# A change to a kernel

A Trainium2 kernel in Tile. Each change is traced through the code before it is run; then its result is given, and at the end why.

## The inputs

From the reference program:

~~~python
D_MODEL = 1024
BATCH = 1
SEQ = 1024
DEPTH = 1
CHUNK = 64
Q_BLOCK = 128
MIX_WIDTH = D_MODEL
RW_HEADS = 8
RW_HEAD_DIM = 64
RW_WIDTH = RW_HEADS * RW_HEAD_DIM
RW_DECAY_LORA = 64
RW_AAA_LORA = 64
RW_GATE_LORA = 128
RW_GN_EPS = 64e-5
MLA_HEADS = 4
MLA_NOPE_DIM = 64
MLA_ROPE_DIM = 32
MLA_V_DIM = 64
MLA_QK_DIM = MLA_NOPE_DIM + MLA_ROPE_DIM
MLA_Q_RANK = 256
MLA_KV_RANK = 128
MLA_WIDTH = MLA_HEADS * MLA_V_DIM
ROPE_THETA = 10000.0
SB_HEADS = 4
SB_HEAD_DIM = 64
SB_WIDTH = SB_HEADS * SB_HEAD_DIM
FFN_HIDDEN = -(-8 * D_MODEL // (3 * 256)) * 256
NORM_EPS = 1e-6
NEG_INF = -1e30
RW_SPLITS = (RW_WIDTH, RW_WIDTH, RW_WIDTH, RW_DECAY_LORA, RW_AAA_LORA, RW_GATE_LORA)
RW_COLS = sum(RW_SPLITS)
REST_SPLITS = (MLA_Q_RANK, MLA_KV_RANK, MLA_ROPE_DIM, SB_WIDTH, SB_WIDTH, SB_WIDTH)
IN_COLS = RW_COLS + sum(REST_SPLITS)
kernel_name = "hybrid_rwkv7_mla_stickbreak_trunk"
~~~

The reference program's inputs, by name, type and shape:

~~~text
x: float32 [1, 1024, 1024]
positions: int32 [1, 1024]
attn_norm_g: float32 [1, 1024]
w_in: float32 [1, 1024, 2976]
rw_shift_mu: float32 [1, 1792]
rw_w_up: float32 [1, 64, 512]
rw_w0: float32 [1, 512]
rw_a_up: float32 [1, 64, 512]
rw_a0: float32 [1, 512]
rw_g_up: float32 [1, 128, 512]
rw_k_k: float32 [1, 512]
rw_k_a: float32 [1, 512]
rw_r_k: float32 [1, 8, 64]
rw_ln_g: float32 [1, 512]
rw_ln_b: float32 [1, 512]
mla_cq_norm_g: float32 [1, 256]
mla_ckv_norm_g: float32 [1, 128]
mla_w_uq: float32 [1, 256, 384]
mla_w_ukv: float32 [1, 128, 512]
mla_q_norm_g: float32 [1, 96]
mla_k_norm_g: float32 [1, 96]
w_o: float32 [1, 1024, 1024]
ffn_norm_g: float32 [1, 1024]
ffn_w_gate: float32 [1, 1024, 2816]
ffn_w_up: float32 [1, 1024, 2816]
ffn_w_down: float32 [1, 2816, 1024]
~~~

## The kernel

This version passes the check below. Parts that the changes do not touch are left out, as marked.

~~~python
import math
from contextlib import ExitStack
import concourse.bass as bass
import concourse.tile as tile
from concourse import mybir
from concourse.masks import make_identity
from concourse._compat import with_exitstack
F32 = mybir.dt.float32
F32R = mybir.dt.float32r
BF16 = mybir.dt.bfloat16
I32 = mybir.dt.int32
AF = mybir.ActivationFunctionType
# ... lines 13 to 16 left out
P = 128
T = 1024
D = 1024
NT = T // P
ND = D // P
HALF = 512
L = 64
NCH = T // L
RWW = 512
RWH = 8
# ... lines 27 to 29 left out
C_CQ, C_CKV, C_KR, C_SQ, C_SK, C_SV = 1792, 2048, 2176, 2208, 2464, 2720
# ... lines 31 to 39 left out
def _two_pi_pieces(n, bits):
    out, rest, scale = [], 2 * math.pi, 2.0 ** (bits - 3)
    for _ in range(n):
# ... lines 43 to 48 left out
def trunk_kernel(ctx: ExitStack, tc: tile.TileContext, a: dict, out: bass.AP):
# ... lines 50 to 52 left out
    wp_cm = tc.tile_pool(name="wp", bufs=2, reuse_waits="tile")
    wp = wp_cm.__enter__()
    dr = ctx.enter_context(tc.tile_pool(name="dr", bufs=1, space=DRAM))
    psum = {}
    def psum_pool(name, **tags):
        if "cm" in psum:
            psum["cm"].__exit__(None, None, None)
        psum["cm"] = tc.tile_pool(name=name, bufs=1, space=PSUM, reuse_waits="tile")
        psum["pool"] = psum["cm"].__enter__()
        psum["tags"] = tags
    def bank(name, tag="b"):
        return psum["pool"].tile([P, HALF], F32, tag=tag, bufs=psum["tags"][tag], name=name)
    psum_pool("ps_a", b=8)
    def raw(ap):
        return ap.bitcast(F32)
# ... lines 68 to 70 left out
    def tt(eng, o, x, y, op):
        eng.tensor_tensor(o, x, y, op=op)
    use_ln_exp()
    bias_n = cp.tile([P, 6], F32, name="bias_n")
    ident = cp.tile([P, P], F32, name="ident")
    make_identity(nc, ident)
    for i, v in enumerate((1e-6, 1e-12, math.pi / 2, 1.0, 0.0)):
# ... lines 78 to 84 stand in the diff
    kr = cp.tile([P, NT, 32], F32, name="kr")
    vec = cp.tile([P, N_ROWS], F32, name="vec")
    omu = cp.tile([P, 14], F32, name="omu")
    oka = cp.tile([P, 4], F32, name="oka")
    nwa = cp.tile([P, 8], F32, name="nwa")
    def vcol(r):
        return vec[:, r : r + 1]
# ... lines 92 to 99 stand in the diff
    d_bv = dr.tile([4, P, T], F32, name="d_bv")
    d_sg = dr.tile([2, P, T], F32, name="d_sg")
    d_sq = dr.tile([4, P, T], F32, name="d_sq")
    d_sk = dr.tile([4, P, T], F32, name="d_sk")
    d_sv = dr.tile([4, T, P], F32, name="d_sv")
    d_mq = dr.tile([4, 2, 96, T], F32, name="d_mq")
    d_mk = dr.tile([4, 2, 96, T], F32, name="d_mk")
    d_mv = dr.tile([4, T, P], F32, name="d_mv")
    d_x1 = dr.tile([T, D], F32, name="d_x1")
    d_h = dr.tile([FFN, T], F32, name="d_h")
    def x8(name):
        return xp.tile([P, 4, HALF], F32R, tag="x8", bufs=8, name=name)
    def norm_transpose(pool, xt, gB, dsts, tb, tagp, bufs=2):
        xs = pool.tile([P, D], F32, tag="xs", bufs=bufs, name=f"xs{tagp}{tb}")
        ss = pool.tile([P, 2], F32, tag="ss", bufs=2, name=f"ss{tagp}{tb}")
        nc.scalar.activation(xs, xt, AF.Square, accum_out=ss[:, 0:1])
        nc.scalar.activation(ss[:, 1:2], ss[:, 0:1], AF.Ln, scale=1.0 / D, bias=EPS6)
        nc.scalar.activation(ss[:, 1:2], ss[:, 1:2], AF.Exp, scale=-0.5)
        nc.vector.scalar_tensor_tensor(xs, xt, ss[:, 1:2], gB, op0=ALU.mult, op1=ALU.mult)
        o = (tb % 4) * P
        for g in range(2):
            pp = bank(f"ptr{tagp}{tb}_{g}")
# ... lines 122 to 125 left out
            nc.scalar.activation(h[:, :, o : o + P], pv, AF.Copy)
            tt(nc.vector, l[:, :, o : o + P], pv, raw(h[:, :, o : o + P]), ALU.subtract)
    WMAX = 4 * 288
    def wtiles(name, n):
        r = wp.tile([P, WMAX], F32, tag="wr", bufs=3, name=f"wr_{name}")
        h = wp.tile([P, WMAX], F32R, tag="wh", bufs=2, name=f"wh_{name}")
        l = wp.tile([P, WMAX], F32R, tag="wl", bufs=2, name=f"wl_{name}")
        return r[:, 0:n], h[:, 0:n], l[:, 0:n]
    def wsplit(r, h, l):
        nc.scalar.activation(h, r, AF.Copy)
        tt(nc.gpsimd, l, r, raw(h), ALU.subtract)
# ... lines 137 to 149 left out
    def in_half(w, hf, name):
        o = bank(f"ip_{name}{hf}")
# ... lines 152 to 160 left out
        if name not in begun:
            begin_cols(c0, name)
        w, o = begun.pop(name)
        return [o, in_half(w, 1, name)]
    with tc.tile_pool(name="p0", bufs=2, reuse_waits="tile") as p0:
# ... lines 166 to 172 stand in the diff
        def row_vectors():
            rows = p0.tile([N_ROWS, P], F32, name="rows")
            for r0, n, nm in ((R_MU, 14, "rw_shift_mu"), (R_W0, 4, "rw_w0"), (R_A0, 4, "rw_a0"), (R_KK, 4, "rw_k_k"),
                              (R_KA, 4, "rw_k_a"), (R_LNG, 4, "rw_ln_g"), (R_LNB, 4, "rw_ln_b"), (R_CQ, 2, "mla_cq_norm_g"),
                              (R_CKV, 1, "mla_ckv_norm_g")):
                nc.gpsimd.dma_start(rows[r0 : r0 + n, :], a[nm].rearrange("o (r c) -> (o r) c", c=P))
            nc.gpsimd.dma_start(rows[R_RK : R_RK + 4, :], a["rw_r_k"].rearrange("o (r e) c -> (o r) (e c)", e=2))
            pt = bank("pt_vec")
            nc.tensor.transpose(pt[:, 0:N_ROWS], rows, ident[0:N_ROWS, 0:N_ROWS])
            nc.vector.tensor_copy(vec, pt[:, 0:N_ROWS])
            nc.vector.tensor_scalar(omu, vec[:, R_MU : R_MU + 14], -1.0, 1.0, op0=ALU.mult, op1=ALU.add)
            nc.vector.tensor_scalar(oka, vec[:, R_KA : R_KA + 4], -1.0, 1.0, op0=ALU.mult, op1=ALU.add)
            nc.vector.tensor_scalar_mul(nwa, vec[:, R_W0 : R_W0 + 8], -1.0)
        for tb in range(NT):
            norm_transpose(p0, xin[tb], gB, xT[tb // 4], tb, "a", 4)
# ... lines 188 to 201 left out
    def shifted(dst, os_, cb):
        for hf in range(2):
            o, d_ = os_[hf], dst[hf]
            nc.scalar.activation(d_, o, AF.Copy, scale=omu[:, cb : cb + 1])
            if hf == 0:
                nc.vector.tensor_scalar_mul(car[:, cb : cb + 1], o[:, HALF - 1 : HALF], vcol(R_MU + cb))
            else:
                tt(nc.vector, d_[:, 0:1], d_[:, 0:1], car[:, cb : cb + 1], ALU.add)
            nc.vector.scalar_tensor_tensor(d_[:, 1:HALF], o[:, 0 : HALF - 1], vcol(R_MU + cb), d_[:, 1:HALF],
                                           op0=ALU.mult, op1=ALU.add)
    sp_cm = tc.tile_pool(name="sp", bufs=1)
    sp = sp_cm.__enter__()
    def stg(name, dt=F32R):
        return sp.tile([P, T], dt, tag="stg", bufs=4, name=name)
# ... lines 216 to 228 left out
    def kv_rows(kvw, tb):
        o = bank(f"kv{tb}")
        hf, s_ = tb // 4, slice((tb % 4) * P, (tb % 4) * P + P)
# ... lines 232 to 234 left out
        nc.scalar.activation(kr[:, tb, :], o[:, 0:32], AF.Copy)
        vhl = rows_vhl(sp, f"svhl{tb}")
        ov = o[:, 32:288].rearrange("p (h d) -> p h d", h=4)
        nc.scalar.activation(vhl[:, :, 0, :], ov, AF.Copy)
        tt(nc.vector, vhl[:, :, 1, :], ov, raw(vhl[:, :, 0, :]), ALU.subtract)
        nc.sync.dma_start(d_sv[:, tb * P : (tb + 1) * P, :].rearrange("h t d -> t h d"), raw(vhl).rearrange("p h s d -> p h (s d)"))
    def sb_block(c0, dst, blk, nm):
        os_ = inproj_cols(c0 + blk * P, f"{nm}{blk}")
        h, l = stg(f"sth{nm}{blk}"), stg(f"stl{nm}{blk}")
        for hf in range(2):
            ts_ = slice(hf * HALF, (hf + 1) * HALF)
            nc.scalar.activation(h[:, ts_], os_[hf], AF.Copy)
            tt(nc.vector, l[:, ts_], os_[hf], raw(h[:, ts_]), ALU.subtract)
        for e in range(2):
            nc.sync.dma_start(dst[2 * blk + e, 0:64, :], raw(h)[e * 64 : e * 64 + 64, :])
            nc.sync.dma_start(dst[2 * blk + e, 64:128, :], raw(l)[e * 64 : e * 64 + 64, :])
    with tc.tile_pool(name="qa", bufs=1) as qa:
# ... lines 252 to 256 left out
        nc.vector.scalar_tensor_tensor(cent, onesblk, -1.0 / 64, ident, op0=ALU.mult, op1=ALU.add)
# ... lines 258 to 263 left out
        rst = qa.tile([P, 8, 65], F32, name="rst")
        nc.gpsimd.memset(rst, 1.0)
        nc.gpsimd.memset(rst[:, :, 0:1], 0.0)
        sge = [qa.tile([P, 8, 65], F32, name=f"sge{i}") for i in range(2)]
        for t_ in sge:
# ... lines 269 to 276 stand in the diff
        wah = qa.tile([P, T], F32R, name="wah")
        wal = qa.tile([P, T], F32R, name="wal")
        def h2(name, tag, bufs=1):
            return qa.tile([P, HALF], F32, tag=tag, bufs=bufs, name=name)
        def ch8(ap):
            return ap.rearrange("p (c t) -> p c t", t=L)
        def wdad():
# ... lines 284 to 286 left out
            for hf in range(2):
                ts_ = slice(hf * HALF, (hf + 1) * HALF)
                nc.scalar.activation(wa[hf][0:64, :], wa[hf][0:64, :], AF.Tanh)
                nc.scalar.activation(wah[:, ts_], wa[hf], AF.Copy)
                tt(nc.vector, wal[:, ts_], wa[hf], raw(wah[:, ts_]), ALU.subtract)
            use_ln_exp()
        def lora(pr, hf, e, name):
            o = bank(name)
            rs, cs, ts_ = slice(e * 64, e * 64 + 64), slice(pr * P, pr * P + P), slice(hf * HALF, (hf + 1) * HALF)
            mm3(o, lorh[rs, cs], lorl[rs, cs], wah[rs, ts_], wal[rs, ts_], True, True)
            return o
        KRV = [[None] * 3 for _ in range(4)]
# ... lines 299 to 303 left out
        tmp = {}
        def sigmoid3(dst, o, bias, t_):
            nc.scalar.activation(t_, o, AF.Exp, scale=-1.0, bias=bias)
            nc.scalar.activation(t_, t_, AF.Ln, bias=one_c)
            nc.scalar.activation(dst, ch8(t_) if len(dst.shape) == 3 else t_, AF.Exp, scale=-1.0)
        def s1(pr, hf):
            n = f"{pr}_{hf}"
# ... lines 311 to 317 left out
            av = h2(f"av{n}", "av", 2)
            sigmoid3(av, oa, nwa[:, 4 + pr : 5 + pr], av)
            cs = qa.tile([P, 8, 65], F32, tag="cs", name=f"cs{n}")
            nc.vector.tensor_tensor_scan(cs.rearrange("p c t -> p (c t)"), rst.rearrange("p c t -> p (c t)"),
                                         sg.rearrange("p c t -> p (c t)"), 0.0, op0=ALU.mult, op1=ALU.add)
            Pe = qa.tile([P, 8, 65], F32, tag="Pe", bufs=2, name=f"Pe{n}")
            nc.scalar.activation(Pe, cs, AF.Exp, scale=-KAPPA)
            iP = h2(f"iP{n}", "iP", 2)
            nc.scalar.activation(ch8(iP), cs[:, :, 1:65], AF.Exp, scale=KAPPA)
            nc.gpsimd.tensor_copy(plt[:, pr, hf * 8 : hf * 8 + 8], Pe[:, :, 64])
            tmp[n] = (sq, av, Pe, iP)
        def s2(pr, hf):
            n = f"{pr}_{hf}"
            sq, av, Pe, iP = tmp[n]
            k_, r_ = KRV[pr][0][hf], KRV[pr][1][hf]
            oss = bank(f"ss{n}")
# ... lines 334 to 339 left out
            AR = qa.tile([P, 8, 2, L], F32, tag="AR", bufs=2, name=f"AR{n}")
            BK = qa.tile([P, 8, 2, L], F32, tag="BK", bufs=2, name=f"BK{n}")
            nc.vector.scalar_tensor_tensor(AR[:, :, 0, :], ch8(kkn), -1.0, Pe[:, :, 0:64], op0=ALU.mult, op1=ALU.mult)
            tt(nc.gpsimd, AR[:, :, 1, :], ch8(r_), Pe[:, :, 1:65], ALU.mult)
            tt(nc.vector, kkn, kkn, av, ALU.mult)
            tt(nc.vector, BK[:, :, 0, :], ch8(kkn), ch8(iP), ALU.mult)
            nc.vector.tensor_scalar(av, av, vcol(R_KA + pr), oka[:, pr : pr + 1], op0=ALU.mult, op1=ALU.add)
            tt(nc.vector, av, av, k_, ALU.mult)
            tt(nc.vector, BK[:, :, 1, :], ch8(av), ch8(iP), ALU.mult)
            nc.vector.scalar_tensor_tensor(av, av, vcol(R_RK + pr), r_, op0=ALU.mult, op1=ALU.mult)
            for e in range(2):
                cs_, rows_ = slice(hf * 8, hf * 8 + 8), slice(e * 64, e * 64 + 64)
                nc.sync.dma_start(d_lt[cs_, 0:64, 2 * pr + e, 0:64].rearrange("c k t -> k c t"), AR[rows_, :, 0, :])
                nc.sync.dma_start(d_rx[cs_, 0:64, 2 * pr + e, :].rearrange("c k t -> k c t"), AR[rows_, :, 1, :])
            tmp[n] = (AR, BK, av)
        def s3(pr, hf):
            n = f"{pr}_{hf}"
            AR, BK, rk = tmp[n]
            v_ = KRV[pr][2][hf]
            for q in range(2):
                c0 = hf * 8 + q * 4
                for e in range(2):
                    rows_ = slice(e * 64, e * 64 + 64)
                    og = bank(f"g{n}_{e}{q}")
                    for c in range(4):
                        nc.tensor.matmul(og[:, c * P : (c + 1) * P], BK[rows_, q * 4 + c].rearrange("p a t -> p (a t)"),
                                         AR[rows_, q * 4 + c].rearrange("p a t -> p (a t)"), start=True, stop=True)
                    gs = qa.tile([P, 4, P], F32, tag="gs", bufs=2, name=f"gs{n}_{e}{q}")
                    tt(nc.vector, gs, og.rearrange("p (c t) -> p c t", c=4), gmask[:, None, :].to_broadcast([P, 4, P]), ALU.mult)
# ... lines 369 to 372 left out
            tt(nc.vector, BKv, BKv, plt[:, pr, hf * 8 : hf * 8 + 8][:, :, None].to_broadcast([P, 8, 2 * L]), ALU.mult)
            ov = bank(f"vt{n}")
            for j in range(4):
                nc.tensor.matmul(ov[:, j * P : (j + 1) * P], v_[:, j * P : (j + 1) * P], cent, start=True, stop=True)
            st = qa.tile([P, 4, P], F32, tag="st", bufs=2, name=f"vs{n}")
            nc.scalar.activation(st, ov.rearrange("p (c t) -> p c t", c=4), AF.Copy)
            nc.sync.dma_start(d_v[hf * HALF : (hf + 1) * HALF, pr * P : (pr + 1) * P].rearrange("(j s) d -> s j d", s=P), st)
            ob = bank(f"bo{n}")
# ... lines 381 to 383 left out
            for q in range(2):
                c0 = hf * 8 + q * 4
                ot = bank(f"bkt{n}_{q}")
                for c in range(4):
                    nc.tensor.transpose(ot[:, c * P : (c + 1) * P], BKv[:, q * 4 + c], ident)
                st = qa.tile([P, 4, P], F32, tag="st", bufs=2, name=f"bks{n}_{q}")
                nc.scalar.activation(st, ot.rearrange("p (c t) -> p c t", c=4), AF.Copy)
                nc.sync.dma_start(d_bk[c0 : c0 + 4, :, pr * P : (pr + 1) * P].rearrange("c s d -> s c d"), st)
# ... lines 392 to 398 stand in the diff
            posf = qa.tile([P, NT], F32, name="posf")
            nc.vector.tensor_copy(posf, posi)
            ang, kq = cosT, sinT
            tt(nc.vector, ang, posf[:, :, None].to_broadcast([P, NT, 16]), ivf[:, None, :].to_broadcast([P, NT, 16]), ALU.mult)
            MAGIC = 1.5 * 2.0 ** 23
            for pieces in (_two_pi_pieces(9, 3), _two_pi_pieces(2, 20)):
                nc.vector.tensor_scalar(kq, ang, 1.0 / (2 * math.pi), MAGIC, op0=ALU.mult, op1=ALU.add)
                nc.vector.tensor_scalar_add(kq, kq, -MAGIC)
                for c in pieces:
                    nc.vector.scalar_tensor_tensor(ang, kq, -c, ang, op0=ALU.mult, op1=ALU.add)
# ... lines 409 to 414 left out
        for pr in range(4):
# ... lines 416 to 429 left out
        for tb in range(4):
            kv_rows(kvw, tb)
        s3(3, 0)
        s2(3, 1)
        for tb in range(4, 8):
# ... lines 435 to 441 stand in the diff
        while us > 0:
            if side:
                c = next(side[0], None)
                if c is None:
                    side.pop()
# ... lines 447 to 452 left out
    def bg_inproj(c0, name, consume):
        wh, wl = in_weights(c0, name)
        for hf in range(2):
            o = bank(f"ip_{name}{hf}")
            for d in range(ND):
                mm3(o, wh[:, d, :], wl[:, d, :], xT[hf][0][d // 4][:, d % 4, :], xT[hf][1][d // 4][:, d % 4, :],
                    d == 0, d == ND - 1)
                if d < ND - 1:
                    yield 0.65
            consume(hf, o)
            yield 0.65
    def bg_sb(c0, dst, blk, nm):
        h, l = stg(f"sth{nm}{blk}"), stg(f"stl{nm}{blk}")
        def consume(hf, o):
            ts_ = slice(hf * HALF, (hf + 1) * HALF)
            nc.scalar.activation(h[:, ts_], o, AF.Copy)
            tt(nc.vector, l[:, ts_], o, raw(h[:, ts_]), ALU.subtract)
        yield from bg_inproj(c0 + blk * P, f"{nm}{blk}", consume)
        for e in range(2):
            nc.sync.dma_start(dst[2 * blk + e, 0:64, :], raw(h)[e * 64 : e * 64 + 64, :])
            nc.sync.dma_start(dst[2 * blk + e, 64:128, :], raw(l)[e * 64 : e * 64 + 64, :])
    HB = L // 2
# ... lines 475 to 477 left out
    left, fin = {}, {}
    def pool_left(key, name):
        left[key + "_cm"] = tc.tile_pool(name=name, bufs=1, reuse_waits="tile")
        left[key] = left[key + "_cm"].__enter__()
        return left[key]
    def pool_close(key):
        left[key + "_cm"].__exit__(None, None, None)
    qo = pool_left("qo", "qo")
    qb = pool_left("qb", "qb")
    TT = qi.tile([P, 2, HB, HB], F32, name="TT")
    XB = qi.tile([P, 2, HB, HB], F32, name="XB")
    zb = cp.tile([P, D], F32, tag="gB", name="zb")[0:HB, 0 : NCH * HB].rearrange("p (c t) -> p c t", t=HB)
    nc.gpsimd.memset(zb, 0.0)
    nc.gpsimd.memset(XB, 0.0)
    for b in range(2):
        for h in range(RWH):
            nc.sync.dma_start(TT[h * NCH : (h + 1) * NCH, b], d_a[h, :, b * HB : (b + 1) * HB, b * HB : (b + 1) * HB])
        nc.gpsimd.memset(XB[:, b].rearrange("p a b -> p (a b)")[:, 0 : HB * HB : HB + 1], 1.0)
    def inverse_steps(j0, j1):
        for j in range(j0, j1, -1):
            w = HB - j
            tms = [qi.tile([P, 256], F32, tag=f"TM{b}", bufs=1, name=f"TM{b}_{j}")[:, 0 : j * w].rearrange("p (a b) -> p a b", b=w)
                   for b in range(2)]
            for b in range(2):
                tt(nc.vector, tms[b], TT[:, b, 0:j, j][:, :, None].to_broadcast([P, j, w]),
                   XB[:, b, j, j:HB][:, None, :].to_broadcast([P, j, w]), ALU.mult)
            for b in range(2):
                tt(nc.vector, XB[:, b, 0:j, j:HB], XB[:, b, 0:j, j:HB], tms[b], ALU.add)
    def inverse_out():
# ... lines 507 to 509 left out
        for b in range(2):
            r0, r1 = b * HB, (b + 1) * HB
            for h in range(RWH):
                nc.sync.dma_start(d_rx[:, L + r0 : L + r1, h, r0:r1], XB[h * NCH : (h + 1) * NCH, b])
    for h in range(RWH):
        nc.sync.dma_start(d_rx[:, L + HB : 2 * L, h, 0:HB].rearrange("n a b -> a n b"), zb)
    hb = {(tag, g): qi.tile([P, NCH, HB], F32, name=f"{tag}{g}") for tag in ("a21", "x11", "x22", "mgr", "mgm") for g in range(2)}
    def hb_rows(tag, h):
        return hb[tag, h // 4][h % 4 * HB : (h % 4 + 1) * HB]
    def merge_loads():
        for h in range(RWH):
            nc.sync.dma_start(hb_rows("x11", h), d_x1t[h * NCH : (h + 1) * NCH].rearrange("n a b -> a n b"))
            nc.sync.dma_start(hb_rows("x22", h), d_rx[:, L + HB : 2 * L, h, HB:L].rearrange("n a b -> a n b"))
    def merge_a(h):
        a21, x11, r = (hb_rows(tag, h) for tag in ("a21", "x11", "mgr"))
        o = bank(f"mga{h}", "cu")
        for c in range(NCH):
            nc.tensor.matmul(o[0:HB, c * HB : (c + 1) * HB], a21[:, c, :], x11[:, c, :], start=True, stop=True)
# ... lines 528 to 538 stand in the diff
    ukvl = qb.tile([P, 512], F32R, name="ukvl")
    g32 = qb.tile([P, 2, 32], F32, name="g32")
    gcol = qb.tile([P, 2], F32, name="gcol")
    def mla_weights():
        uq = wp.tile([P, WMAX], F32, tag="wr", bufs=3, name="uq")[:, 0:768]
        nc.sync.dma_start(uq.rearrange("p (d c) -> p d c", d=2), a["mla_w_uq"][0].rearrange("(d p) c -> p d c", p=P))
        wsplit(uq, uqh.rearrange("p d c -> p (d c)"), uql.rearrange("p d c -> p (d c)"))
        ukv = wp.tile([P, WMAX], F32, tag="wr", bufs=3, name="ukv")[:, 0:512]
# ... lines 547 to 549 left out
        for i, nm in enumerate(("mla_q_norm_g", "mla_k_norm_g")):
            nc.sync.dma_start(g32[:, i, :], a[nm][0, 64:96].partition_broadcast(P))
            nc.sync.dma_start(gcol[0:64, i : i + 1], a[nm][:, 0:64].rearrange("o c -> c o"))
    lat = {}
    def bg_latent(c0, gr, name, i):
        if i == 0:
            h, l = stg(f"cth{name}"), stg(f"ctl{name}")
        else:
            h, l = (qb.tile([P, T], F32R, tag=f"lat{q}", bufs=1, name=f"ct{q}{name}") for q in range(2))
        s = qb.tile([P, T], F32, tag="cts", bufs=2, name=f"cts{name}")
        def consume(hf, o):
            ts_ = slice(hf * HALF, (hf + 1) * HALF)
            nc.scalar.activation(h[:, ts_], o, AF.Copy, scale=vcol(gr))
            nc.vector.scalar_tensor_tensor(l[:, ts_], o, vcol(gr), raw(h[:, ts_]), op0=ALU.mult, op1=ALU.subtract)
            nc.scalar.activation(s[:, ts_], o, AF.Square)
        yield from bg_inproj(c0, name, consume)
        lat[name] = (h, l, s)
    def latent_rstd(sqs, n, name):
        o = bank(f"lr{name}")
        for tb in range(NT):
# ... lines 570 to 575 left out
    def head_norm(X, gi, nm, q):
# ... lines 577 to 581 left out
        nc.vector.tensor_reduce(rs_, sq, op=ALU.add, axis=AX.X)
# ... lines 583 to 591 left out
        tt(nc.gpsimd, x1, tm[0], tm[1], ALU.subtract)
        tt(nc.gpsimd, x2, tm[2], tm[3], ALU.add)
    def head_out(X, gi, dst, nm, q, h0):
        o = bank(f"tq{nm}{q}{h0}")
# ... lines 596 to 601 left out
        nc.scalar.activation(t_[:, :, 0], ov, AF.Copy, scale=gcol[0:96, gi : gi + 1])
        nc.vector.scalar_tensor_tensor(t_[:, :, 1], ov, gcol[0:96, gi : gi + 1], raw(t_[:, :, 0]), op0=ALU.mult, op1=ALU.subtract)
        nc.sync.dma_start(dst[h0 : h0 + 2, :, :, q * NQ * P : (q + 1) * NQ * P].rearrange("h s d t -> d (h s) t"),
                          raw(t_).rearrange("p h s t -> p (h s) t"))
    def q_up(q):
        X = qb.tile([P, NQ, 4, 96], F32, tag="QK", bufs=2, name=f"Q{q}")
        for j in range(NQ):
            tb = q * NQ + j
            s_ = slice(tb * P, (tb + 1) * P)
            o = bank(f"uq{tb}")
            for i in range(2):
                ch, cl, _ = lat[f"cq{i}"]
                mm3(o[:, 0:384], ch[:, s_], cl[:, s_], uqh[:, i, :], uql[:, i, :], i == 0, i == 1)
            nc.scalar.activation(X[:, j].rearrange("p h d -> p (h d)"), o[:, 0:384], AF.Copy, scale=lat["rq"][:, tb : tb + 1])
        head_norm(X, 0, "q", q)
        return X
    def kv_up(q):
        X = qb.tile([P, NQ, 4, 96], F32, tag="QK", bufs=2, name=f"Kt{q}")
        ch, cl, _ = lat["ckv"]
        rk = lat["rkv"]
        for j in range(NQ):
            tb = q * NQ + j
            s_ = slice(tb * P, (tb + 1) * P)
            o = bank(f"ukv{tb}")
            mm3(o, ch[:, s_], cl[:, s_], ukvh, ukvl, True, True)
            ov = o.rearrange("p (h d) -> p h d", h=4)
            nc.scalar.activation(X[:, j, :, 0:64], ov[:, :, 0:64], AF.Copy, scale=rk[:, tb : tb + 1])
            nc.gpsimd.tensor_copy(X[:, j, :, 64:96], kr[:, tb, :][:, None, :].to_broadcast([P, 4, 32]))
            vhl = rows_vhl(qb, f"mvhl{tb}")
            nc.scalar.activation(vhl[:, :, 0, :], ov[:, :, 64:128], AF.Copy, scale=rk[:, tb : tb + 1])
            nc.vector.scalar_tensor_tensor(vhl[:, :, 1, :], ov[:, :, 64:128], rk[:, tb : tb + 1], raw(vhl[:, :, 0, :]),
                                           op0=ALU.mult, op1=ALU.subtract)
            nc.sync.dma_start(d_mv[:, tb * P : (tb + 1) * P, :].rearrange("h t d -> t h d"),
                              raw(vhl).rearrange("p h s d -> p h (s d)"))
# ... lines 636 to 638 left out
    def gd_in(hf, o):
        if hf == 0:
            g_ = qb.tile([P, T], F32, tag="cts", bufs=2, name="gds")
            gds.extend((g_[:, 0:HALF], g_[:, HALF:T]))
        nc.scalar.activation(gds[hf], o, AF.Copy, scale=omu[:, 13:14])
        if hf == 0:
            nc.vector.tensor_scalar_mul(car[:, 13:14], o[:, HALF - 1 : HALF], vcol(R_MU + 13))
        else:
            tt(nc.vector, gds[1][:, 0:1], gds[1][:, 0:1], car[:, 13:14], ALU.add)
        nc.vector.scalar_tensor_tensor(gds[hf][:, 1:HALF], o[:, 0 : HALF - 1], vcol(R_MU + 13), gds[hf][:, 1:HALF],
                                       op0=ALU.mult, op1=ALU.add)
    def gd_out():
        gdh, gdl = stg("gdh"), stg("gdl")
        for hf in range(2):
            ts_ = slice(hf * HALF, (hf + 1) * HALF)
# ... lines 654 to 657 left out
        nc.sync.dma_start(d_sg[0], raw(gdh))
        nc.sync.dma_start(d_sg[1], raw(gdl))
    def bg_project():
        yield from bg_sb(C_SK, d_sk, 0, "sk")
        mla_weights()
        for i in range(2):
            yield from bg_latent(C_CQ + i * P, R_CQ + i, f"cq{i}", i)
        latent_rstd([lat[f"cq{i}"][2] for i in range(2)], 256, "q")
        xs = []
        for q in range(2):
            xs.append(q_up(q))
            yield 2.0
        yield from bg_sb(C_SQ, d_sq, 1, "sq")
        for q in range(2):
            for h0 in (0, 2):
                head_out(xs[q], 0, d_mq, "q", q, h0)
                yield 0.45
            xs.append(q_up(q + 2))
            yield 2.0
        yield from bg_latent(C_CKV, R_CKV, "ckv", 1)
        for q in range(2, 4):
# ... lines 679 to 685 stand in the diff
        for q in range(2):
            xs.append(kv_up(q))
# ... lines 688 to 695 stand in the diff
            if q < 2:
                xs.append(kv_up(q + 2))
                yield 1.3
    mix = [[[None, None] for s in range(2)] for hf in range(2)]
    def background():
        yield from bg_project()
# ... lines 702 to 704 left out
        for g in (1, 0):
            for hf in range(2):
                for s in range(2):
                    mix[hf][s][g] = x8(f"mix{hf}{s}{g}")
        pool_left("qc", "qc")
        pool_left("qe", "qe")
        fin["cm"] = tc.tile_pool(name="qs", bufs=1, side="right", reuse_waits="tile")
        qs = fin["qs"] = fin["cm"].__enter__()
        gup = wp.tile([P, WMAX], F32, tag="wr", bufs=3, name="gup")[:, 0:RWW]
        nc.sync.dma_start(gup, a["rw_g_up"][0])
        fin["g"] = [qs.tile([P, RWW], F32R, name=f"gup{x}") for x in "hl"]
        wsplit(gup, *fin["g"])
        yield from bg_attend()
    def av_tasks(W, vt, j, name, dst, e):
        nb = 2 * j + 2
        st = {}
        def transposes(g):
            o = bank(f"wt{name}{g}")
            last = g == nb // 2 - 1
            for sb in range(2):
                for i in range(2):
                    if 2 * g + sb <= 2 * j + i:
                        nc.tensor.transpose(o[:, (sb * 2 + i) * P : (sb * 2 + i + 1) * P],
                                            W[i][:, (2 * g + sb) * P : (2 * g + sb + 1) * P], ident)
            wh = left["qc"].tile([P, HALF], F32R, tag="t2", bufs=5, name=f"wth{name}{g}")
            wl = left["qc"].tile([P, HALF], F32R, tag="t2", bufs=5, name=f"wtl{name}{g}")
            for lo, hi in (((0, 256), (384, 512)) if last else ((0, 512),)):
                nc.scalar.activation(wh[:, lo:hi], o[:, lo:hi], AF.Copy)
                tt(nc.vector, wl[:, lo:hi], o[:, lo:hi], raw(wh[:, lo:hi]), ALU.subtract)
            st[g] = (wh, wl)
            return 0.43
# ... lines 736 to 742 stand in the diff
            if last:
                nc.tensor.matmul(acc, v0, wh[:, 0:256], start=True, stop=False)
                nc.tensor.matmul(acc[:, P:256], v1, wh[:, 384:512], start=False, stop=False)
                nc.tensor.matmul(acc[:, P:256], v1, wl[:, 384:512], start=False, stop=False)
                nc.tensor.matmul(acc, v0, wl[:, 0:256], start=False, stop=g == 0)
            else:
                for v, lo in ((v0, 0), (v1, 256)):
                    nc.tensor.matmul(acc, v, wh[:, lo : lo + 256], start=False, stop=False)
                    nc.tensor.matmul(acc, v, wl[:, lo : lo + 256], start=False, stop=g == 0 and lo > 0)
            if g == 0:
                tmp = left["qc"].tile([64, 256], F32, tag="avt", bufs=2, name=f"avt{name}")
                nc.scalar.activation(tmp, acc[64:128, :], AF.Copy)
                tt(nc.vector, dst[e * 64 : e * 64 + 64, 2 * j * P : 2 * j * P + 256], acc[0:64, :], tmp, ALU.add)
            return 0.43
        gs_ = list(range(nb // 2 - 1, -1, -1))
        tasks = []
        for k, g in enumerate(gs_):
            tasks.append(lambda g=g: transposes(g))
            if k:
                tasks.append(lambda g=gs_[k - 1]: products(g))
        tasks.append(lambda: products(0))
        return tasks
    def mix_out(y, blk, j):
        hf, cs = j // 2, slice(j % 2 * 256, j % 2 * 256 + 256)
        h, l = mix[hf][0][1][:, blk, cs], mix[hf][1][1][:, blk, cs]
        ys = y[:, j * 256 : (j + 1) * 256]
        nc.scalar.activation(h, ys, AF.Copy)
        tt(nc.gpsimd, l, ys, raw(h), ALU.subtract)
    def big(name):
        return left["qe"].tile([P, T + 1], F32, tag="big", bufs=5, name=name)
    def spans(n):
        return [(k0, min(n, k0 + HALF)) for k0 in range(0, n, HALF)]
    def sb_weights(h, i, tl, W):
        QS, KH, KL = tl
        n = (i + 1) * P
        qs = QS[:, i * P : (i + 1) * P]
        st, w, C = big(f"st{h}_{i}"), big(f"w{h}_{i}"), big(f"C{h}_{i}")
        for k0, k1 in spans(n):
            z = bank(f"z{h}_{i}_{k0}")[:, 0 : k1 - k0]
# ... lines 782 to 785 left out
            nc.scalar.activation(st[:, k0:k1], z, AF.Sigmoid, scale=-SB_SCALE)
            nc.scalar.activation(w[:, k0:k1], z, AF.Sigmoid, scale=SB_SCALE)
        nc.gpsimd.memset(C[:, n : n + 1], 1.0)
        nc.vector.tensor_tensor_scan(C[:, n - 1 :: -1], st[:, n - 1 :: -1], zero_c.to_broadcast([P, n]), 1.0,
                                     op0=ALU.mult, op1=ALU.add)
        tt(nc.gpsimd if i in SB_POOL else nc.vector, w[:, 0:n], w[:, 0:n], C[:, 1 : n + 1], ALU.mult)
        W.append(w)
        return n * 0.00085
    def mla_weights_of(h, i, tl, W):
        qh, ql, kh, kl = tl
        n = (i + 1) * P
        qs = slice(i * P, (i + 1) * P)
        mx = left["qc"].tile([P, 8], F32, tag="mx", bufs=4, name=f"mx{h}_{i}")
        w = big(f"mw{h}_{i}")
        zs = []
        for q, (k0, k1) in enumerate(spans(n)):
            z = bank(f"m{h}_{i}_{k0}")[:, 0 : k1 - k0]
# ... lines 803 to 814 left out
        if len(zs) == 2:
            tt(nc.vector, mx[:, 4:5], mx[:, 4:5], mx[:, 5:6], ALU.add)
# ... lines 817 to 819 left out
        else:
            nc.scalar.activation(w[:, 0:n], w[:, 0:n], AF.Copy, scale=mx[:, 6:7])
        W.append(w)
        return n * 0.00127
    def head_tile(odd, i, name):
        if odd:
            if i == 3:
                return cp.tile([P, T], F32R, tag="gB", name=name)
            return wp.tile([P, WMAX], F32R, tag="wr", bufs=3, name=name)[:, 0:T]
        return wp.tile([P, WMAX], F32R, tag="wh" if i < 2 else "wl", bufs=2, name=name)[:, 0:T]
    loaded = {}
    def head_load(H):
        if H in loaded or H > 7:
            return
        h = H % 4
        if H < 4:
            tl = [head_tile(H % 2, i, f"sqk{H}{i}") for i in range(3)]
            nc.sync.dma_start(raw(tl[0]), d_sq[h])
            for t_, lo in ((tl[1], 0), (tl[2], 64)):
                for r0 in (0, 64):
                    nc.sync.dma_start(raw(t_)[r0 : r0 + 64, :], d_sk[h, lo : lo + 64, :])
        else:
            tl = [head_tile(H % 2, i, f"mqk{H}{i}") for i in range(4)]
            for i, t_ in enumerate(tl):
                nc.sync.dma_start(raw(t_)[0:96, :], (d_mq, d_mk)[i // 2][h, i % 2])
            tl = [t_[0:96] for t_ in tl]
        loaded[H] = tl
    values = {}
    def head_values(H):
        if H not in values and H < 8:
            vt = values[H] = left["qc"].tile([P, NT, P], F32R, tag="vt", bufs=2, name=f"vt{H}")
            nc.sync.dma_start(raw(vt), (d_sv, d_mv)[H // 4][H % 4].rearrange("(b p) d -> p b d", p=P))
    def units():
        order = [(H, j) for H in range(6) for j in range(4)] + [(6, 0), (6, 1), (7, 0), (7, 1), (6, 2), (7, 2), (6, 3), (7, 3)]
        y = None
        for H, j in order:
            if H % 2 == 0 and j == 0:
                y = left["qc"].tile([P, T], F32, tag="y", bufs=2, name=f"y{H}")
            head_load(H)
            head_values(H)
            if j == (1 if H == 6 else 2):
                head_load(H + 1)
                head_values(H + 1)
            tl, vt = loaded[H], values[H]
            W, blk, e = [], 2 - 2 * (H // 4) + H % 4 // 2, H % 2
            f = sb_weights if H < 4 else mla_weights_of
            yield ([lambda i=i: f(H % 4, i, tl, W) for i in (2 * j, 2 * j + 1)],
                   lambda W=W, vt=vt, j=j, H=H, y=y, e=e: av_tasks(W, vt, j, f"{H}_{j}", y, e),
                   (lambda y=y, blk=blk, j=j: mix_out(y, blk, j)) if e else None)
    def bg_attend():
        prev, fin = [], None
        for tasks, later, done in units():
            k = -(-len(prev) // (len(tasks) + 1))
            for t_ in tasks:
                yield t_()
                for p_ in prev[:k]:
                    yield p_()
                prev = prev[k:]
            for p_ in prev:
                yield p_()
            if fin:
                fin()
            prev, fin = later(), done
# ... lines 883 to 889 stand in the diff
    for j0 in range(HB - 1, 0, -6):
        inverse_steps(j0, max(j0 - 6, 0))
        fill(FILL_INV)
    for h in range(RWH):
        nc.sync.dma_start(hb_rows("a21", h), d_a[h, :, 0:HB, HB:L].rearrange("c s t -> s c t"))
    inverse_out()
    merge_loads()
    fill(FILL_OUT)
    for h in range(RWH):
        merge_a(h)
        fill(FILL_MG)
        if h:
            merge_b(h - 1)
            fill(FILL_MG / 2)
    merge_b(RWH - 1)
    fill(FILL_END)
    qi_cm.__exit__(None, None, None)
    qr_cm = tc.tile_pool(name="qr", bufs=1, side="right", reuse_waits="tile")
    qr = qr_cm.__enter__()
    PL = qr.tile([64, RWH, NCH], F32, name="PL")
    nc.sync.dma_start(PL, d_pl.rearrange("(h k) c -> k h c", k=64))
    yn4 = [None] * 4
# ... lines 912 to 919 stand in the diff
        if c == 0:
# ... lines 921 to 928 stand in the diff
            nc.tensor.matmul(o[0:64, hs[h]], Lt[:, h, 0:64], S[:, hs[h]], start=True, stop=True)
        u0 = qr.tile([P, RWW], F32, tag="u0", bufs=1, name=f"u0s{c}")[64:128]
        nc.scalar.activation(u0, o[0:64, :], AF.Copy)
        nxt = chain_loads(c + 1) if c + 1 < NCH else None
        if nxt is not None:
            PS = qr.tile([64, RWW], F32, tag="PS", bufs=1, name=f"PS{c}")
            tt(nc.gpsimd, PS.rearrange("k (h v) -> k h v", h=RWH), S[0:64].rearrange("k (h v) -> k h v", h=RWH),
               PL[:, :, c : c + 1].to_broadcast([64, RWH, 64]), ALU.mult)
        fill(FILL)
        o = bank(f"u_{c}", "cu")
        for h in range(RWH):
            nc.tensor.matmul(o[0:64, hs[h]], RX[64:128, h, :], u0[:, hs[h]], start=True, stop=True)
        nc.scalar.activation(U[0:64, :], o[0:64, :], AF.Copy)
        fill(FILL)
        if nxt is not None:
            o = bank(f"s_{c}", "cu")
            for h in range(RWH):
                nc.tensor.matmul(o[0:64, hs[h]], BKt[:, hs[h]], U[:, hs[h]], start=True, stop=True)
            tt(nc.vector, nxt[1][0:64, 0, :], o[0:64, :], PS, ALU.add)
        if c % 2 == 0:
            state["y"] = bank(f"y_{c}", "cy")
        y = state["y"]
        r0 = (c % 2) * 64
        for h in range(RWH):
            nc.tensor.matmul(y[r0 : r0 + 64, hs[h]], Lt[:, h, 64:128], U[:, hs[h]], start=True, stop=False)
            nc.tensor.matmul(y[r0 : r0 + 64, hs[h]], RX[0:64, h, :], S[0:64, hs[h]], start=False, stop=True)
# ... lines 955 to 959 left out
        fill(FILL)
# ... lines 961 to 963 left out
    def group_rows(tb, y):
        while side:
            fill(0.1)
        yn = qr.tile([P, RWW], F32, tag="yn", bufs=4, name=f"yn{tb}")
        nc.scalar.activation(yn, y, AF.Copy)
        sq = qr.tile([P, HALF], F32, tag="gq", bufs=1, name=f"gnq{tb}")
        nc.scalar.activation(sq, y, AF.Square)
        if tb % 4 == 0:
            gnv["v"] = qr.tile([P, 4, RWH], F32, tag="gnv", bufs=2, name=f"gnv{tb}")
        nc.vector.tensor_reduce(gnv["v"][:, tb % 4, :], sq.rearrange("p (h v) -> p h v", h=RWH), op=ALU.add, axis=AX.X)
        yn4[tb % 4] = yn
    def rsqrt(x, y, t):
        nc.vector.tensor_scalar(y.bitcast(I32), x.bitcast(I32), 1, None, op0=ALU.logical_shift_right)
        nc.vector.tensor_scalar(y.bitcast(I32), y.bitcast(I32), -1.0, float(0x5F3759DF), op0=ALU.mult, op1=ALU.add)
        for _ in range(3):
            tt(nc.vector, t, y, y, ALU.mult)
            nc.vector.scalar_tensor_tensor(t, t, -0.5, x, op0=ALU.mult, op1=ALU.mult)
            nc.vector.scalar_tensor_tensor(y, t, 1.5, y, op0=ALU.add, op1=ALU.mult)
    def rw_finish(hf, yn4, gv):
        while mix[0][0][0] is None:
            next(back["gen"])
        qs, (guph, gupl) = fin["qs"], fin["g"]
        ts_ = slice(hf * HALF, (hf + 1) * HALF)
        v = gv.rearrange("p a b -> p (a b)")
        rs_, tq = (qr.tile([P, 32], F32, tag=f"gnr{i}", bufs=2, name=f"gnr{i}{hf}") for i in range(2))
        nc.vector.tensor_scalar(v, v, 1.0 / 64, 64e-5, op0=ALU.mult, op1=ALU.add)
        rsqrt(v, rs_, tq)
        for j in range(4):
            yv = yn4[j].rearrange("p (h v) -> p h v", h=RWH)
            tt(nc.vector, yv, yv, rs_[:, j * 8 : (j + 1) * 8][:, :, None].to_broadcast([P, RWH, 64]), ALU.mult)
        yield 0.5
        sg = qs.tile([P, 2, HALF], F32R, tag="sg", bufs=1, name=f"sg{hf}")
        yts = [f2(f"yt{hf}{pr}") for pr in range(4)]
        for pr in range(4):
            nc.scalar.dma_start(yts[pr], d_bv[pr, :, ts_])
        nc.scalar.dma_start(raw(sg), d_sg[:, :, ts_].rearrange("s p t -> p s t"))
# ... lines 1000 to 1010 stand in the diff
            nc.scalar.activation(h, yt, AF.Copy)
            tt(nc.gpsimd, l, yt, raw(h), ALU.subtract)
            yield 1.4
    for c in range(NCH):
        chain_step(c)
    for _ in side.pop():
# ... lines 1017 to 1033 left out
    wo0 = wo_load(qd, 0, lambda d: wp.tile([P, WMAX], F32, tag="wr", bufs=3, name=f"wor0{d}")[:, 0 : 2 * HALF])
    fill(1000)
    pool_close("qe")
    pool_close("qc")
    wp_cm.__exit__(None, None, None)
    psum_pool("ps_c", b=8)
    gB2 = cp.tile([P, D], F32, tag="gB", name="gB_ffn")
    nc.sync.dma_start(gB2, a["ffn_norm_g"][0].partition_broadcast(P))
# ... lines 1042 to 1046 left out
    A11, A12 = [[None, None] for _ in range(2)]
# ... lines 1048 to 1053 left out
    def split512(src, name):
        h, l = (left["qw"].tile([P, HALF], F32R, tag="bw", bufs=12, name=f"{x}_{name}") for x in "hl")
        hv, lv = (t_.rearrange("p (d c) -> p d c", d=src.shape[1]) if len(src.shape) == 3 else t_ for t_ in (h, l))
        nc.scalar.activation(hv, src, AF.Copy)
        tt(nc.gpsimd, lv, src, raw(hv), ALU.subtract)
        return h, l
    def pair_weights(wn, jj):
# ... lines 1061 to 1065 left out
        def T(i):
            if i not in Ts:
                x, y = {1: lambda: (B[0][1], B[0][0]), 2: lambda: (B[1][1], T(1)), 3: lambda: (B[1][1], B[0][1]),
                        4: lambda: (B[1][0], T(2))}[i]()
                t_ = left["qw"].tile([P, 4, P], F32, tag="ts", bufs=3, name=f"T{i}{wn}{jj}")
                tt(nc.vector, t_, x, y, ALU.subtract)
                Ts[i] = t_
            return Ts[i]
        def get(p):
            src = {1: lambda: B[0][0], 2: lambda: B[1][0], 3: lambda: B[1][1], 4: lambda: T(4), 5: lambda: T(1),
                   6: lambda: T(2), 7: lambda: T(3)}[p]()
            return split512(src, f"{wn}{jj}_{p}")
        return get
    def staged(name):
        return left["qw"].tile([P, HALF], F32, tag="cc", bufs=3, name=name)
    def seven(wn, jj, order, dst):
# ... lines 1082 to 1084 left out
        for p in order:
            h, l = (t_.rearrange("p (d c) -> p d c", d=4) for t_ in get(p))
            xh, xl = operand[p]
            o = M[p] = bank(f"P{p}{n}")
            for d in range(4):
                mm3(o, h[:, d, :], l[:, d, :], xh[:, d, :], xl[:, d, :], d == 0, d == 3)
            yield
            if p == 1:
                c1 = staged(f"c1{n}")
                nc.scalar.activation(c1, o, AF.Copy)
            elif p == 2:
                tt(nc.vector, dst[0][0], c1, o, ALU.add)
            elif p == 6:
                tt(nc.vector, c1, c1, o, ALU.add)
# ... lines 1099 to 1105 left out
    with tc.tile_pool(name="q5", bufs=1, reuse_waits="tile") as q5:
# ... lines 1107 to 1176 left out
    with tc.tile_pool(name="q6", bufs=1, reuse_waits="tile") as q6:
# ... lines 1178 to 1216 left out
        for hf in range(2):
            acc = [[bank(f"fd{hf}{tb}{nh}") for nh in range(2)] for tb in range(4)]
# ... lines 1219 to 1269 left out
~~~

## The check

Each version is built for the chip and then run in the instruction-level simulator with its race detector on. The run must end, and the outputs must be finite and agree with the reference within bounds. A version can fail by a data race, a semaphore race, a deadlock, NaN or inf, wrong values, a read of memory that it has not written, or a refusal by the build. The simulator fills memory that was never written with NaN and refuses most reads of bytes that still belong to an earlier tile. Tile gives a tile its slot at its first write; tiles of one tag take their slots in the order in which the code first writes them, while other ready work may be reordered; a deadlock over slots is found when the kernel is built.

## Change 1, to the kernel above

~~~diff
--- before.py
+++ after.py
@@ -78,7 +78,6 @@
         nc.gpsimd.memset(bias_n[:, i : i + 1], v)
     EPS6, EPS12, HPI, one_c, zero_c = (bias_n[:, i : i + 1] for i in range(5))
     gB = cp.tile([P, D], F32, tag="gB", name="gB_attn")
-    nc.gpsimd.dma_start(gB, a["attn_norm_g"][0].partition_broadcast(P))
     posi = cp.tile([P, NT], I32, name="posi")
     cosT = cp.tile([P, NT, 16], F32, name="cosT")
     sinT = cp.tile([P, NT, 16], F32, name="sinT")
@@ -92,8 +91,8 @@
     d_a = dr.tile([RWH, NCH, L, L], F32, name="d_a")
     d_ch = dr.tile([NCH, P, 4 * RWW], F32, name="d_ch")
     d_lt = d_ch[:, :, 0 : 2 * RWW].rearrange("c p (h t) -> c p h t", h=RWH)
-    d_rx = d_ch[:, :, 2 * RWW : 3 * RWW].rearrange("c p (h t) -> c p h t", h=RWH)
-    d_bk = d_ch[:, :, 3 * RWW : 4 * RWW]
+    d_bk = d_ch[:, :, 2 * RWW : 3 * RWW]
+    d_rx = d_ch[:, :, 3 * RWW : 4 * RWW].rearrange("c p (h t) -> c p h t", h=RWH)
     d_v = dr.tile([T, RWW], F32, name="d_v")
     d_pl = dr.tile([RWW, NCH], F32, name="d_pl")
     d_x1t = dr.tile([RWH * NCH, L // 2, L // 2], F32, name="d_x1t")
@@ -166,7 +165,9 @@
         xin = []
         for tb in range(NT):
             xt = p0.tile([P, D], F32, tag="xin", bufs=NT, name=f"xin{tb}")
-            (nc.sync if tb % 2 == 0 else nc.scalar).dma_start(xt, a["x"][0, tb * P : (tb + 1) * P, :])
+            nc.sync.dma_start(xt, a["x"][0, tb * P : (tb + 1) * P, :])
+            if tb == 0:
+                nc.sync.dma_start(gB, a["attn_norm_g"][0].partition_broadcast(P))
             xin.append(xt)
             if tb == 3:
                 w_first = in_weights(12 * P, "wdad")
@@ -269,8 +270,8 @@
             nc.gpsimd.memset(t_[:, :, 0:1], 0.0)
         plt = qa.tile([P, 4, NCH], F32, name="plt")
         lor = wp.tile([P, WMAX], F32, tag="wr", bufs=3, name="lor")[:, 0:RWW]
-        nc.gpsimd.dma_start(lor[0:64, :], a["rw_w_up"][0])
-        nc.gpsimd.dma_start(lor[64:128, :], a["rw_a_up"][0])
+        nc.sync.dma_start(lor[0:64, :], a["rw_w_up"][0])
+        nc.sync.dma_start(lor[64:128, :], a["rw_a_up"][0])
         lorh = qa.tile([P, RWW], F32R, name="lorh")
         lorl = qa.tile([P, RWW], F32R, name="lorl")
         wsplit(lor, lorh, lorl)
@@ -392,7 +393,7 @@
             if hf == 1:
                 nc.sync.dma_start(d_pl[pr * P : (pr + 1) * P, :], plt[:, pr, :])
         def rotary():
-            nc.gpsimd.dma_start(posi, a["positions"][0].rearrange("(b p) -> p b", p=P))
+            nc.sync.dma_start(posi, a["positions"][0].rearrange("(b p) -> p b", p=P))
             ivf = qa.tile([P, 16], F32, name="ivf")
             for i, f in enumerate(INV_FREQ):
                 nc.gpsimd.memset(ivf[:, i : i + 1], f)
@@ -435,7 +436,7 @@
             kv_rows(kvw, tb)
         s3(3, 1)
         sb_block(C_SQ, d_sq, 0, "sq")
-    psum_pool("ps_b", b=5, cu=2, cy=1)
+    psum_pool("ps_b", b=5, av=1, cu=1, cy=1)
     back = {"gen": iter(())}
     side = []
     def fill(us):
@@ -528,11 +529,11 @@
         nc.scalar.activation(r.rearrange("p c t -> p (c t)"), o[0:HB, :], AF.Copy)
     def merge_b(h):
         r, x22, m = (hb_rows(tag, h) for tag in ("mgr", "x22", "mgm"))
-        o = bank(f"mgb{h}", "cu")
+        o = bank(f"mgb{h}", "av")
         for c in range(NCH):
             nc.tensor.matmul(o[0:HB, c * HB : (c + 1) * HB], r[:, c, :], x22[:, c, :], start=True, stop=True)
         nc.scalar.activation(m.rearrange("p c t -> p (c t)"), o[0:HB, :], AF.Copy)
-        nc.sync.dma_start(d_rx[:, L : L + HB, h, HB:L].rearrange("n a b -> a n b"), m)
+        nc.scalar.dma_start(d_rx[:, L : L + HB, h, HB:L].rearrange("n a b -> a n b"), m)
     uqh = qb.tile([P, 2, 384], F32R, name="uqh")
     uql = qb.tile([P, 2, 384], F32R, name="uql")
     ukvh = qb.tile([P, 512], F32R, name="ukvh")
@@ -679,7 +680,6 @@
             for h0 in (0, 2):
                 head_out(xs[q], 0, d_mq, "q", q, h0)
                 yield 0.45
-        yield from bg_sb(C_SK, d_sk, 1, "sk")
         latent_rstd([lat["ckv"][2]], 128, "kv")
         yield 0.5
         xs = []
@@ -688,8 +688,10 @@
             yield 1.3
         yield from bg_inproj(13 * P, "gd", gd_in)
         gd_out()
-        head_load(0)
         for q in range(4):
+            if q == 2:
+                yield from bg_sb(C_SK, d_sk, 1, "sk")
+                head_load(0)
             for h0 in (0, 2):
                 head_out(xs[q], 1, d_mk, "k", q, h0)
                 yield 0.45
@@ -736,7 +738,7 @@
         def products(g):
             last = g == nb // 2 - 1
             if last:
-                st["acc"] = bank(f"av{name}")[:, 0:256]
+                st["acc"] = bank(f"av{name}", "av")[:, 0:256]
             acc = st["acc"]
             wh, wl = st.pop(g)
             v0, v1 = vt[:, 2 * g, :], vt[:, 2 * g + 1, :]
@@ -883,7 +885,7 @@
         for p_ in prev:
             yield p_()
         fin()
-    FILL_INV, FILL_OUT, FILL_MG, FILL_END, FILL = 6, 14, 2, 0, 2.1
+    FILL_INV, FILL_OUT, FILL_MG, FILL_END, FILL = 6, 14, 2, 0, 1.9
     SB_POOL, MLA_POOL = (1, 3, 5), (0, 2, 4, 6)
     back["gen"] = background()
     fill(2)
@@ -912,8 +914,9 @@
     def chain_loads(c):
         CT = qr.tile([P, 4 * RWW], F32, tag="CT", bufs=2, name=f"CT{c}")
         SU = qr.tile([P, 2, RWW], F32, tag="SU", bufs=2, name=f"SU{c}")
-        nc.scalar.dma_start(CT, d_ch[c])
         nc.scalar.dma_start(SU[64:128], d_v[c * L : (c + 1) * L, :][:, None, :].to_broadcast([L, 2, RWW]))
+        for cs in ((slice(0, 3 * RWW), slice(3 * RWW, 4 * RWW)) if c == 0 else (slice(0, 4 * RWW),)):
+            nc.scalar.dma_start(CT[:, cs], d_ch[c, :, cs])
         return CT, SU
     state = {}
     def chain_step(c):
@@ -921,8 +924,8 @@
             state["n"] = chain_loads(0)
             nc.vector.memset(state["n"][1][0:64, 0, :], 0.0)
         CT, SU = state["n"]
-        Lt, RX = (CT[:, i * RWW : 2 * RWW + i // 2 * RWW].rearrange("p (h t) -> p h t", h=RWH) for i in (0, 2))
-        BKt, S, U = CT[:, 3 * RWW : 4 * RWW], SU[:, 0], SU[:, 1]
+        Lt, RX = (CT[:, i * RWW : j * RWW].rearrange("p (h t) -> p h t", h=RWH) for i, j in ((0, 2), (3, 4)))
+        BKt, S, U = CT[:, 2 * RWW : 3 * RWW], SU[:, 0], SU[:, 1]
         hs = [slice(h * 64, h * 64 + 64) for h in range(RWH)]
         o = bank(f"u0_{c}", "cu")
         for h in range(RWH):
@@ -1000,11 +1003,11 @@
         yield 0.5
         for pr in range(4):
             cs, yt = slice(pr * P, (pr + 1) * P), yts[pr]
-            o = bank(f"yt{hf}{pr}")
+            o = bank(f"yt{hf}{pr}", "cu")
             for j in range(4):
                 nc.tensor.transpose(o[:, j * P : (j + 1) * P], yn4[j][:, cs], ident)
             nc.vector.scalar_tensor_tensor(yt, o, vcol(R_LNG + pr), yt, op0=ALU.mult, op1=ALU.add)
-            og = bank(f"gg{hf}{pr}")
+            og = bank(f"gg{hf}{pr}", "cu")
             mm3(og, guph[:, cs], gupl[:, cs], sg[:, 0], sg[:, 1], True, True)
             nc.vector.scalar_tensor_tensor(yt, yt, vcol(R_LNB + pr), og, op0=ALU.add, op1=ALU.mult)
             h, l = mix[hf][0][0][:, pr, :], mix[hf][1][0][:, pr, :]
~~~

### Trace

1. Hunks in order.
- `gB` load leaves the gpsimd queue and is issued on sync after `xin0`.
- `d_bk` and `d_rx` swap columns of `d_ch`: `d_bk` takes 1024:1536 and `d_rx` 1536:2048.
- All `xin` loads go to sync.
- `lor` (tag `wr`) and `posi` loads go to sync.
- `ps_b` goes from b=5, cu=2, cy=1 to b=5, av=1, cu=1, cy=1.
- `merge_b` takes its bank from `av`, and its store goes to the ACT queue.
- `bg_sb(C_SK, d_sk, 1, "sk")` and `head_load(0)` move into the k loop at q == 2.
- The attention `acc` comes from `av`.
- `FILL` goes from 2.1 to 1.9.
- `chain_loads` loads SU first and splits CT for c == 0. `RX` and `BKt` follow the column swap.
- The `yt` and `gg` banks of `rw_finish` come from `cu`.

2. `gB`: is it written before its first read? The write sits at tb == 0 of the input loop. The first read is in `norm_transpose(p0, xin[tb], gB, ...)`, a later loop. Tag `gB` is next taken by `zb`, much later. The source is fp32 into fp32, so no cast ties it to GpSimd. `lor` is fp32 to fp32 and `posi` int32 to int32. The Trainium skill's DMA page ties only casts and accumulates to GpSimd, so sync is legal. The `posi` pattern gives 1024 single-element descriptors, far below the 65,535 per engine.

3. Can sync block on `lor`? At most, its `wr` slot waits for an earlier weight tile to be split. That tile's load and split stand earlier in program order, and the order of first writes within `wr` is unchanged. Every wait points backward, so there is no cycle. The `xin` tiles have NT = 8 slots, so those loads wait on no slot.

4. Layout. `Lt` is `CT[:, 0:1024]` as (h=8, t=128), matching `d_lt`. `RX` is `CT[:, 1536:2048]` as (8, 64), matching `d_rx`. `BKt` is `CT[:, 1024:1536]`, matching `d_bk`. The printed writers (`s2`, `s3`, `inverse_out`, the `zb` stores, `merge_b`) all use the names `d_lt`, `d_rx` and `d_bk`, so they move together.
For c == 0 the slices 0:1536 and 1536:2048 cover all 2048 columns of CT. Other c use 0:2048. No byte of CT is left unwritten.

5. Could the first CT read miss the `merge_b` store, now on the same ACT queue? Queue order would not be enough, since the skill's DMA page says two DMAs on one engine are not ordered. However, both go through the tile `d_ch`. The store touches columns of `d_rx`, and the second slice reads those columns, so Tile records a read-after-write on DRAM and waits for completion. The first slice reads only `d_lt` and `d_bk`, which `merge_b` does not write. Closed by `d_ch` being a `dr` tile.

6. Banks: 5+1+1+1 = 8, each [128, 512] fp32, one 2 KiB bank. All eight are used and none exceeded. Tags asked for in the printed code under `ps_b` are `b`, `cu`, `cy` and `av`, all present in `psum["tags"]`.

7. `cu` with one slot in the chain. `u0_c` is written by PE and released by the ACT copy to `u0`. `u_c` needs that `u0` anyway. `u_c` is released by the copy into `U[0:64]`, which `s_c` needs. `s_c` is released by the vector add into `nxt`, which `u0_{c+1}` needs. Each wait repeats a data dependence. For c = 15 no `s_` exists. `merge_a` copies its bank out at once.

8. Can `rw_finish` hold `cu` across a yield and stall the chain? `fill` calls stand after `u0` is copied, after `U` is copied and after the y matmuls, so no chain `cu` tile is open there. In `rw_finish`, `o` is consumed by the first `scalar_tensor_tensor` before `og` is first written. `og` is consumed by the second one, before `yield 1.4`. The reader of `o` needs `yts[pr]`, whose load is issued on the ACT queue before `yield`. Nothing it needs comes after a chain matmul. Closed.

9. `av` with one slot. `acc` is opened in `products(last)` and held over yields until `g == 0`. Can two be open? `bg_attend` drains all of `prev` before `prev, fin = later(), done`, so the next unit's products start after the last one's release. For j = 0, nb = 2, and the tile opens and closes in one call. For j = 3 there are four products on one tile. Closed for attention alone.

10. Can `merge_b` ask for `av` while `acc` is open? That would make `merge_b` wait on later products. Costs must be counted, taking `fill` as subtracting each yielded cost. fill(2) takes 4 steps of 0.65. Four fills of 6 take 40, reaching 44 of the 48 steps of sk0, cq0 and cq1. The fifth takes 4 more steps and two 2.0 yields. The sixth takes 10 of sq1's 16. fill(14) takes the last 6, two groups of 0.45, 0.45, 2.0, and 7 of ckv.
Merges: h=0 takes 4 (11 of 16). h=1 takes 4, then one step plus 0.45. h=2 takes 0.45 three times, 0.5 and 1.3, then 1.3. h=3 takes gd 4 then 2. h=4 takes 4 then 2. h=5 takes 4, ending gd, then 0.45, 0.45, 1.3. h=6 takes 0.45, 0.45, 1.3, then 2 of sk1. h=7 takes 4 then 2, so 8 of sk1's 16.
`merge_b(7)` comes then, with `bg_attend` not begun: 5.2 of sk1 and 1.8 of `head_out` remain. Tag `av` is free of `acc` throughout the merges. The exact subtraction is in a left-out line, but the margin is about 7, plus the first units that never hold `acc` over a yield.

11. Moved sk1 and `head_load(0)`. The latter takes two `wh` and one `wl`, held through head 0. After it no `in_weights` call is printed: sk1 is the last and precedes it, while `gup` uses `wr`. Were it left before sk1, both `wh` slots would be held. The order given avoids this. `head_load(0)` reads `d_sq[0]` (block 0) and `d_sk[0]` (block 0 from sk0), both written. `d_sk[2]` and `d_sk[3]` come from sk1, before heads 2 and 3.

12. Tag `stg`, four slots: sq0, sk0, cq0, sq1, then gd, then sk1. gd and sk1 need slots freed by earlier tiles: cq0's last reader is `q_up(3)`, earlier, and sq1's are already stored. Tag `QK`, two slots: at q == 2, xs[2] and xs[3] are live and sk1 takes none. `cts` order is cq0, cq1, ckv, gd, as before, and `latent_rstd` for kv comes before gd.

13. `FILL` 1.9: `rw_finish` itself advances the generator while `mix[0][0][0] is None`, and `fill(1000)` drains the rest. A slower fill leaves nothing unwritten. `SU` before CT only reorders issue, and row 0:64 is still memset for c == 0.

14. Weighing. No fault was found. The riskiest access is the one-slot `av` bank shared by `merge_b` and `acc`. It is closed by the count of step 10 and by `prev` being drained before `later()`. Next is `cu` in `rw_finish`, closed by both reads standing before `yield 1.4`. The remaining doubt is in left-out lines using `cu`. The forecast is a pass.

Verdict before the run: it passes the check (chance of passing: 86 in 100).

### Result

The version passed the check.

## Why change 1 passed

A near version deadlocked:

~~~text
DeadlockException: Deadlock detected!
Tile sqk11_4327 (needed by I-4330, InstDMACopy from kernel.py::842) is waiting for a slot of tag 'wr' of pool 'wp' (bufs=3); all of that tag's slots are held by gup_4242, sqk10_4326, wr_sk1_4019.
Tile wh_sk1_4020 (needed by I-4023, InstActivation from kernel.py::135) is waiting for a slot of tag 'wh' of pool 'wp' (bufs=2); all of that tag's slots are held by sqk00_3885, sqk01_3886.
Tile CT10_5562 (needed by I-5564, InstDMACopy from kernel.py::914) is waiting for a slot of tag 'CT' of pool 'qr' (bufs=2); all of that tag's slots are held by CT8_5157, CT9_5377.
[cut]
~~~

From that version to this one (the hunks that bear on the fault; 13 others are left out):

~~~diff
--- before.py
+++ after.py
@@ -688,8 +689,8 @@
         yield from bg_inproj(13 * P, "gd", gd_in)
         gd_out()
-        head_load(0)
         for q in range(4):
             if q == 2:
                 yield from bg_sb(C_SK, d_sk, 1, "sk")
+                head_load(0)
             for h0 in (0, 2):
                 head_out(xs[q], 1, d_mk, "k", q, h0)
~~~

The easiest place to break is tag `wh`, with `bufs=2`. `head_load(0)` calls `head_tile` with `odd` 0, so tiles 0 and 1 take both `wh` slots and tile 2 takes a `wl` slot. Head 0 reads them only in `bg_attend`, which follows the whole of `bg_project`. `bg_sb(C_SK, d_sk, 1, "sk")` needs a `wh` slot for its weights.

In this version `bg_sb(C_SK, d_sk, 1, "sk")` stands directly before `head_load(0)`, both under `if q == 2`. The sk1 weights are therefore split and used before the head tiles take the slots, and no later printed call takes weights through `wh`.

The near version called `head_load(0)` before the `q` loop and left sk1 inside it. Its message names the result: `wh_sk1_4020` waits while both slots are held by `sqk00_3885` and `sqk01_3886`. Their release needs head 0's matmuls, which the code writes after sk1. `wr_sk1_4019` cannot be released until its split writes `wh`, so `sqk11_4327` waits as well. The `CT10_5562` wait is likely a consequence further down.

The deciding rule comes from the stated check and the message: one tag's tiles take slots in written order, and the cycle is found at build. No program resulted, so nothing reached a chip.

The trace in hindsight. Step 11 decided it: "Were it left before sk1, both `wh` slots would be held" is the near version's fault. Step 14 nevertheless ranked `av` as riskiest.

Step 3 is false in "the order of first writes within `wr` is unchanged": moving `lor` keeps its place, but sk1's `wr` tile now follows gd's instead of preceding ckv's `latent_rstd` and gd.

Step 10 is false in "the first units that never hold `acc` over a yield": only j = 0 has one products call; j = 1 has nb = 4, two calls, and holds it across a yield. Its count otherwise recomputes: 8 of 16 sk1 steps before `merge_b(7)`, leaving 5.2 + 1.8 = 7.0. It rests on left-out lines of `fill`.

The pass settles the build-time doubts over `av`, `cu` and `wh`.

To carry over. When a weight projection and a head load that share a slot tag are moved, check that every projection using the tag is written before the long-lived head tiles fill its slots, or else only after the last readers of those head tiles.
